# A change to a kernel

A Trainium2 kernel in raw Bass. Each change is traced through the code before it is run; then its result is given, and at the end why.

## The inputs

From the reference program:

~~~python
D_MODEL = 1024
BATCH = 1
SEQ = 256
DEPTH = 1
GRID_W = 64
CTX_LEN = 256
N_HEADS = 4
D_KEY = D_MODEL // 2
D_VAL = D_MODEL
HEAD_K = D_KEY // N_HEADS
HEAD_V = D_VAL // N_HEADS
DECAY_RANK = 16
DECAY_TAU = 16.0
CHUNK = 64
D_CONV = D_MODEL
CONV_W = 3
D_FF = ((-(-8 * D_MODEL // 3)) + 255) // 256 * 256
EPS = 1e-6
IN_SPLITS = (D_KEY, D_KEY, D_VAL, D_VAL, 2 * DECAY_RANK, D_CONV, D_CONV, D_CONV, D_MODEL, D_MODEL)
N_IN = sum(IN_SPLITS)
Q_BLOCK = 128
D_FF_2 = 2816
FFN_RES_WEIGHT = 0.5
ADA_SUBLAYERS = 3
ADA_WIDTH = ADA_SUBLAYERS * 3 * D_MODEL
MLA_HEADS = 8
MLA_Q_RANK = 256
MLA_KV_RANK = 128
MLA_NOPE = 64
MLA_ROPE = 32
MLA_V = 64
ROPE_THETA = 10000.0
CA_HEADS = 8
CA_HEAD_DIM = 64
CA_LEFT_CHUNKS = 8
CA_BAND = CA_LEFT_CHUNKS + 1
MAX_REL_DIST = 256
CA_WIDTH = CA_HEADS * CA_HEAD_DIM
MLA_OUT_WIDTH = MLA_HEADS * MLA_V
W_IN_COLS = MLA_Q_RANK + MLA_KV_RANK + MLA_ROPE + 3 * CA_WIDTH + 2 * D_MODEL
NEG_INF = -1e30
_drawn_inputs = setup_inputs
def setup_inputs(seed=0):
    out = dict(first_inputs(seed))
    for name, value in second_inputs(seed + 1).items():
        if name != "x":
            out[name + "_2"] = value
    return out
def setup_inputs(seed=0):
    import zlib
    import numpy as np
    out = dict(_drawn_inputs(seed))
    spreads = {}
    factors = {'ctx': 2.909,
     'c_ctx': 4.092,
     'b_ada': 4.261,
     'g_mix': 6.292,
     'w_dec_up': 3.168,
     'b_dec': 38.377,
     'g_head': 64.0,
     'g_ffn': 29.118,
     'g_final': 2.794,
     'mla_q_norm_2': 8.0,
     'mla_kv_norm_2': 3.252,
     'rel_bias_2': 4.617,
     'ffn2_norm_2': 3.999}
    for name, (base, spread) in spreads.items():
        noise = np.random.default_rng([zlib.crc32(name.encode()), seed]).standard_normal(out[name].shape)
        drawn = base * np.exp(spread * noise) if base else spread * noise
        out[name] = __import__('jax').numpy.asarray(drawn.astype(out[name].dtype))
    for name, factor in factors.items():
        out[name] = (out[name] * factor).astype(out[name].dtype)
    return out
~~~

## The kernel

This version passes the check below. Parts that the changes do not touch are left out, as marked.

~~~python
import math
from contextlib import ExitStack
import concourse.bass as bass
from concourse import mybir
F32 = mybir.dt.float32
F32R = mybir.dt.float32r
U32 = mybir.dt.uint32
I32 = mybir.dt.int32
ALU = mybir.AluOpType
ACT = mybir.ActivationFunctionType
AX = mybir.AxisListType
P = 128
D = 1024
T = 256
TT = T // P
KD = D // P
EPS = 1e-6
H1, HK, HV = 4, 128, 256
RANK = 16
CH = 64
NC = T // CH
DFF = 2816
NF = DFF // 256
H2 = 8
NOPE, ROPE, VD = 64, 32, 64
HR = ROPE // 2
QH = NOPE + ROPE
NEG = -1e30
QR, KVR = 256, 128
UC = 256
RING = 3
# ... lines 32 to 38 left out
P2 = ([("ql", 0), ("kl", 0), ("cq", 0), ("cq", 1), ("uq", 0), ("ck", 0), ("ck", 1), ("ukv", 0), ("cv", 0), ("cv", 1)]
      + [(s, n) for s in ("ga2", "gb2") for n in range(4)]
      + [("bra", n) for n in range(2)] + [("brb", n) for n in range(2)] + [("out2", n) for n in range(4)])
N1, N2, NFF = len(P1), len(P2), 3 * NF
# ... lines 43 to 49 stand in the diff
TOKEN_MAJOR = ("v", "g", "mix_out", "ql", "kl", "cv", "out2")
# ... lines 51 to 57 stand in the diff
        elif kind in ("bra", "brb"):
            b = [4, 5] if m % 2 == 0 else [6, 7]
# ... lines 60 to 71 left out
    for kind, _ in plan:
        if kind in DVE_EVACS:
# ... lines 74 to 81 left out
JOBS = []
# ... lines 83 to 85 left out
NJ = len(JOBS)
ADA = []
# ... lines 88 to 91 left out
NADA1, NADAF = 20, 10
# ... lines 93 to 95 left out
GATE_UNITS = [0, 20, 24, 36, 48]
NORM_UNITS = {2: (4, 8), 3: (12, 16), 4: (28, 32), 5: (40, 44)}
VEC = {"g_mix": 0, "g_ffn": 8, "ffn1_norm_2": 16, "mix_norm_2": 24, "ffn2_norm_2": 32,
       "b_dec": 40, "w_conv": 48, "mla_q_norm_2": 72, "mla_kv_norm_2": 74}
NVEC = 75
BROWS = 48 + 72
ADA1_STEP = {2 * n + 3: n for n in range(NADA1)}
ADA2_STEP = {2 * n + 1: n for n in range(12)}
def build(nc, a, out, stop=9):
    LIMIT = {1: N1 + 2, 2: N1 + NFF + 2, 3: BASE_P2 + 2, 4: BASE_P2 + N2 + 2}.get(stop, UNITS)
    with ExitStack() as ctx:
        def sb(name, shape, dt=F32):
            return ctx.enter_context(nc.sbuf_tensor(name, shape, dt))
        def sem(name):
            return ctx.enter_context(nc.semaphore(name))
        X = sb("X", [P, TT, D])
        raw = [sb(f"raw{i}", [P, KD * UC]) for i in range(RING)]
        whi = [sb(f"whi{i}", [P, KD * UC], F32R) for i in range(RING)]
        wlo = [sb(f"wlo{i}", [P, KD * UC], F32R) for i in range(RING)]
        ada_raw = sb("ada_raw", [P, KD, UC])
        A_hi = sb("A_hi", [P, KD, T], F32R)
        A_lo = sb("A_lo", [P, KD, T], F32R)
        B_hi = sb("B_hi", [P, KD, T], F32R)
        B_lo = sb("B_lo", [P, KD, T], F32R)
        KB = 256
        arena = sb("arena", [P, 87 * KB])
        ones = sb("ones", [P, P])
        bank = [ctx.enter_context(nc.psum_tensor(f"bank{i}", [P, 512], F32)) for i in range(8)]
# ... lines 124 to 133 left out
        ident = at(85, P)
# ... lines 135 to 142 left out
        vec = cols(80)
        bcol = cols(BROWS)
        c3 = cols(KD, 3)
        shift = cols(2, KD)
        scale = cols(2, KD)
# ... lines 148 to 153 left out
        mhalf = cols(4)
        cos = cols(TT, HR)
        sin = cols(TT, HR)
        acc = at(0, 20 * UC)
        GR = at(20, D)
        ada0 = [at3(8 * j, KD, UC) for j in range(8)]
        ctxX = at3(64, TT, D)
        craw = at3(81, 3, KD)
# ... lines 162 to 168 stand in the diff
        v_c = at3(32, TT, D)
# ... lines 170 to 182 left out
        S = [at3(68, 2, HV), at3(70, 2, HV)]
# ... lines 184 to 198 left out
        sF = at(40, 512)
        hF = at(42, 512)
# ... lines 201 to 214 left out
        U = at(72, 2048)
# ... lines 216 to 234 left out
        hi_ready = sem("hi_ready")
        lo_ready = sem("lo_ready")
        unit_used = sem("unit_used")
# ... lines 238 to 240 left out
        dve_chain = sem("dve_chain")
        pool_chain = sem("pool_chain")
        ada_landed = sem("ada_landed")
        ada_mac = sem("ada_mac")
        start_ada = [sem(f"start_ada{j}") for j in range(8)]
        c_in = sem("c_in")
        c_silu = sem("c_silu")
        vec_in = sem("vec_in")
        x_in = [sem("x_in0"), sem("x_in1")]
        dec_in = sem("dec_in")
        xr_in = sem("xr_in")
# ... lines 252 to 260 stand in the diff
        as_done = sem("as_done")
# ... lines 262 to 266 left out
        xn_done = sem("xn_done")
        tr_done = sem("tr_done")
        h_done = sem("h_done")
        hhi_done = sem("hhi_done")
        hlo_done = sem("hlo_done")
# ... lines 272 to 276 left out
        scan_done = sem("scan_done")
# ... lines 278 to 297 left out
        vlo_done = sem("vlo_done")
# ... lines 299 to 302 left out
        onlo_done = sem("onlo_done")
        mg_done = sem("mg_done")
        mghi_done = sem("mghi_done")
# ... lines 306 to 311 stand in the diff
        lat_n = sem("lat_n")
# ... lines 313 to 325 left out
        jt_sb = sem("jt_sb")
# ... lines 327 to 331 left out
        olo_done = sem("olo_done")
# ... lines 333 to 341 left out
        evac_sem = {"act": act_evac, "dve": dve_evac}
# ... lines 343 to 349 stand in the diff
            w1, w2 = a["w_in"][0], a["w_in_2"][0]
            first = {"dd": (w1, DD0), "k": (w1, K0), "v": (w1, V0), "q": (w1, Q0), "g": (w1, G0), "cb": (w1, CB0),
# ... lines 352 to 374 left out
        def _(sp):
            def load_unit(u, kind, n):
# ... lines 377 to 380 left out
                sp.dma_start(dst, src).then_inc(landed[ring(u)], 16)
            def load_ada(n):
                if n:
                    sp.wait_ge(ada_mac, KD * n)
                sp.dma_start(ada_raw[:], ada_source(n)).then_inc(ada_landed, 16)
            def load_ffn(f):
                w_in, w_out = ffn_w[f]
                u0 = BASE_FFN[f]
# ... lines 389 to 411 stand in the diff
                sp.dma_start(craw[:, s, :], src.rearrange("(p k) -> p k", k=KD)).then_inc(c_in, 16)
            for j in range(8):
                sp.dma_start(ada0[j], a["w_ada"][0].rearrange("(p k) n -> p k n", k=KD)[:, :, UC * j:UC * j + UC])\
                    .then_inc(start_ada[j], 16)
                if j == 3:
                    sp.dma_start(ctxX, a["ctx"].rearrange(tok, p=P)).then_inc(x_in[0], 16)
                    sp.dma_start(X[:], a["x"].rearrange(tok, p=P)).then_inc(x_in[1], 16)
# ... lines 419 to 425 stand in the diff
                if (kind, n) == ("gla_out", 0):
                    sp.wait_ge(on_done, 8)
                    sp.dma_start(Xr, a["x"].rearrange(tok, p=P)).then_inc(xr_in, 16)
            if stop >= 2:
                load_ffn(0)
                sp.wait_ge(x_ready, 2)
                for q, name in enumerate(("g_final", "final_norm_2")):
                    if q == 0:
                        sp.dma_start(finrow[q], a[name].partition_broadcast(P)).then_inc(fin_in, 16)
# ... lines 435 to 456 left out
            for t in range(TT):
                if stop >= 5:
                    sp.wait_ge(out_done, t + 1)
                    sp.dma_start(yv[:, t, :], XN[:, t, :]).then_inc(stored, 16)
                else:
                    sp.wait_ge(x_ready, 2 * stop)
                    sp.dma_start(yv[:, t, :], X[:, t, :]).then_inc(stored, 16)
            sp.wait_ge(stored, 32)
        def norm_source(n):
# ... lines 466 to 471 stand in the diff
            return {6: half, 7: 2 + half, 8: 4 + half, 9: 6 + half}.get(n2)
        def job_slot(n2, half):
# ... lines 474 to 480 left out
        def _(pool):
            n_chain = [0]
            def link(ins):
                n_chain[0] += 1
                ins.then_inc(pool_chain, 1)
                pool.wait_ge(pool_chain, n_chain[0])
# ... lines 487 to 489 left out
            def gate_bias(r):
                blk, c0 = ADA[GATE_UNITS[r]]
                b = a["b_ada"] if blk == 0 else a["b_ada_2"]
                pool.dma_start(GR, b[0, c0:c0 + D].partition_broadcast(P)).then_inc(gr_in, 16)
            def norm(n):
                for t in range(TT):
                    c = 2 * n + t
                    pool.wait_ge(sq_done, c + 1)
                    root(rstd[:, c:c + 1], ss[:, c:c + 1], D).then_inc(rstd_done, 1)
            def full_norm(q):
                for t in range(TT):
# ... lines 501 to 516 stand in the diff
            link(nc.gpsimd.affine_select(out=causal[0][:, CH:P], in_=causal[0][:, CH:P], compare_op=ALU.is_ge,
                                         fill=0.0, base=-CH, pattern=[[0, CH]], channel_multiplier=1))
            link(nc.gpsimd.affine_select(out=causal[1][:, 0:CH], in_=causal[1][:, 0:CH], compare_op=ALU.is_ge,
                                         fill=0.0, base=CH - 1, pattern=[[0, CH]], channel_multiplier=-1))
# ... lines 521 to 528 stand in the diff
                pool.wait_ge(ex_done, g + 1)
                lo, edge = (slice(0, T - 1), slice(T - 1, T)) if d == 0 else (slice(1, T), slice(0, 1))
# ... lines 531 to 569 left out
        def _(act):
            n_chain = [0]
            def link(ins):
                n_chain[0] += 1
                ins.then_inc(act_chain, 1)
                act.wait_ge(act_chain, n_chain[0])
            def run(o, i, f=ACT.Copy, **kw):
                return nc.scalar.activation(o, i, f, **kw)
            def split(u, i=0):
                if isinstance(i, int) and u + 3 * i >= LIMIT:
# ... lines 580 to 586 stand in the diff
                    if n < 2:
# ... lines 588 to 592 left out
                    src = (ctxX if n == 0 else X)[:, t, :]
                    run(junk, src, ACT.Square, accum_out=ss[:, 2 * n + t:2 * n + t + 1]).then_inc(sq_done, 1)
            def modulate(n):
# ... lines 596 to 611 stand in the diff
                b = BANKS1[u]
                act.wait_ge(unit_used, u + 1)
                two = slice(2 * n, 2 * n + 2)
                b3 = [bank[x][:].rearrange("p (m t) -> p m t", m=2) for x in b]
                if kind == "dd":
                    run(ddT[:, 0], b3[0][0:RANK])
                    run(ddT[:, 1], b3[1][0:RANK]).then_inc(act_evac, 1)
# ... lines 619 to 686 left out
            def head_squares():
                act.wait_ge(o_mm, 1)
                for t in range(TT):
# ... lines 690 to 693 left out
                                  accum_out=oss[:, j:j + 1])
# ... lines 695 to 724 stand in the diff
                act.wait_ge(ang_done, 1)
# ... lines 726 to 728 left out
                def evac2(n2):
                    kind, n = P2[n2]
                    b = BANKS2[n2]
                    act.wait_ge(unit_used, BASE_P2 + n2 + 1)
# ... lines 733 to 768 left out
                for n2 in range(N2):
# ... lines 770 to 782 left out
                    for half in range(2):
# ... lines 784 to 789 left out
                        if slot is not None and slot < NJ:
                            j = slot
                            kind, t, heads = JOBS[j]
                            K = P * (t + 1)
# ... lines 794 to 811 left out
            def merge_high(kk, m):
                g = 2 * kk + m
                act.wait_ge(ot_tr, g + 1)
# ... lines 815 to 820 stand in the diff
                src = bass.AP(tensor=v.tensor, offset=0, ap=[[P, n], [1, P]])
                act.dma_start(vrows[r0:r0 + n, :], src).then_inc(vec_in, 16)
# ... lines 823 to 841 stand in the diff
                    evac1(u - 1)
                split(u + 2)
# ... lines 844 to 872 left out
        def _(pe):
            def mm(o, l, r, start, stop, **kw):
                return nc.tensor.matmul(o, l, r, start=start, stop=stop, **kw)
            def three(o, w, x, n, stat_w, first, last, **kw):
                (wh, wl), (xh, xl) = w, x
                for j, (p, q) in enumerate(((wh, xh), (wh, xl), (wl, xh))):
# ... lines 879 to 890 stand in the diff
                        ws = ms if w0 is None else slice(w0, w0 + P)
                        w, xx = (wh[:, k, ws], wl[:, k, ws]), (x[0][:, k, :], x[1][:, k, :])
                    ins = three(o, w, xx, k, not token_major, k == 0, k == KD - 1)
                return ins
# ... lines 895 to 911 stand in the diff
                pe.wait_ge(gr_in, 16 * (r + 1))
# ... lines 913 to 916 left out
                if n is not None:
                    pe.wait_ge(ada_mac, KD * (NORM_UNITS[n][1] + 4))
# ... lines 919 to 927 left out
            def gla(slot):
# ... lines 929 to 934 left out
                q3, k3, qo3 = pair3(q_in), pair3(k_in), pair3(q_out)
# ... lines 936 to 941 stand in the diff
                            c = HK * (2 * p + h)
                            ins = mm(bank[6 + s][:, T * h:T * h + T], wdec[:, d, c:c + HK], ddT[:, 1 - s, d, :],
# ... lines 944 to 983 left out
            def scan_step(g, n):
# ... lines 985 to 994 left out
                if n < 3:
# ... lines 996 to 998 left out
                                 v_l[rows, t, v0:v0 + HV], True, True)
# ... lines 1000 to 1014 stand in the diff
                    for t in range(TT):
                        for x in range(2):
                            for k in range(2):
                                ts, cs = slice(P * t, P * t + P), slice(512 * x, 512 * x + 512)
# ... lines 1019 to 1055 stand in the diff
                        kind, t, heads = JOBS[slot]
                        K = P * (t + 1)
                        if slot:
                            pe.wait_ge(js_sb, slot)
# ... lines 1060 to 1100 left out
                for n2, (kind, n) in enumerate(P2):
                    u = BASE_P2 + n2
                    b = BANKS2[n2]
# ... lines 1104 to 1111 stand in the diff
                        wh = whi[s][:, 0:nk * w].rearrange("p (k w) -> p k w", k=nk)
                        wl = wlo[s][:, 0:nk * w].rearrange("p (k w) -> p k w", k=nk)
                        for t in range(TT):
                            ts = slice(P * t, P * t + P)
                            for x in range(2):
                                cs = slice(x * w // 2, (x + 1) * w // 2)
# ... lines 1118 to 1120 left out
                                                k == 0, k == nk - 1)
# ... lines 1122 to 1135 stand in the diff
                                            (B_hi[:, 4 * kk + k, :], B_lo[:, 4 * kk + k, :]), k, True,
# ... lines 1137 to 1146 stand in the diff
                    if kind == "ukv":
# ... lines 1148 to 1166 left out
            def after_half(n2, half, job, out_group):
# ... lines 1168 to 1184 left out
                slot = job_slot(n2, half)
                if slot is not None:
                    if slot == 0:
                        pe.wait_ge(qk_sb, 8)
                        pe.wait_ge(act_evac, EV2[P2.index(("ukv", 0))][1])
# ... lines 1190 to 1216 stand in the diff
                if kind == "gla_out" and n == 0:
# ... lines 1218 to 1235 stand in the diff
                        ins.then_inc(unit_used, 1)
# ... lines 1237 to 1263 left out
        def _(dve):
            n_chain = [0]
            def link(ins):
                n_chain[0] += 1
                ins.then_inc(dve_chain, 1)
                dve.wait_ge(dve_chain, n_chain[0])
            def tt(o, x, y, op):
                return nc.vector.tensor_tensor(o, x, y, op)
# ... lines 1272 to 1277 left out
            def rest(o, x, hi):
                return tt(o, x, hi.bitcast(F32), ALU.subtract)
# ... lines 1280 to 1293 stand in the diff
                    ins.then_inc(ada_mac, 1)
            def columns(n, b, gain, bias0, src):
                dve.wait_ge(as_mm, max(1, n))
                for s in src:
                    if n < 2:
                        v = bank[b][:, 0:32].rearrange("p (k s) -> p k s", s=2)
                        sh, sc = v[:, 0:KD, s], v[:, KD:2 * KD, s]
                    else:
                        sh, sc = bank[b][:, 0:KD], bank[b][:, KD:2 * KD]
                    tt(shift[:, s, :], sh, bcol[:, bias0:bias0 + KD], ALU.add)
                    link(tt(scale[:, s, :], sc, bcol[:, bias0 + KD:bias0 + 2 * KD], ALU.add))
                    ins = stt(scale[:, s, :], scale[:, s, :], 1.0, vec[:, gain:gain + KD], ALU.add, ALU.mult)
                ins.then_inc(as_done, 1)
# ... lines 1307 to 1312 left out
            def norm(n):
                src, dst = (ctxX if n == 0 else X), norm_source(n)
                for t in range(TT):
                    c = 2 * n + t
                    dve.wait_ge(rstd_done, c + 1)
                    ts(dst[:, t, :], src[:, t, :], rstd[:, c:c + 1], None, ALU.mult).then_inc(xn_done, 1)
# ... lines 1319 to 1324 left out
            def evac1(u):
# ... lines 1326 to 1369 left out
                elif kind == "gla_out":
                    T = (T0, T1)[n % 2]
# ... lines 1372 to 1381 left out
            def residual(u, n, b, count, old):
                T = (T0, T1)[n % 2].rearrange("p (t d) -> p t d", t=TT)
# ... lines 1384 to 1388 left out
                tt(T, bank[b][:].rearrange("p (t d) -> p t d", t=TT), g, ALU.mult).then_inc(dve_evac, 1)
# ... lines 1390 to 1394 left out
            def gla(slot):
                g, r = divmod(slot, 8)
# ... lines 1397 to 1402 stand in the diff
                        for h in range(2):
# ... lines 1404 to 1453 left out
            def norm_heads():
                dve.wait_ge(gh_in, 16)
                for t in range(TT):
                    dve.wait_ge(orstd_done, t + 1)
                    for h in range(H1):
                        stt(on[:, t, HV * h:HV * h + HV], bank[2 * t + h // 2][:, HV * (h % 2):HV * (h % 2) + HV],
# ... lines 1460 to 1475 stand in the diff
                        n1 = NADA1 + NADAF * f
# ... lines 1477 to 1503 stand in the diff
                    link(ins)
                    for x in range(2):
                        cs = slice(512 * x, 512 * x + 512)
# ... lines 1507 to 1525 left out
            def second():
# ... lines 1527 to 1624 left out
                for n2 in range(N2):
# ... lines 1626 to 1657 left out
                    if n2 in ADA2_STEP:
                        n = ADA_P2 + ADA2_STEP[n2]
                        p = UC * ada_pos(n)
                        adapt(n, 0, acc[:, p:p + UC], ADA[n][0])
# ... lines 1662 to 1669 stand in the diff
            split(1)
# ... lines 1671 to 1687 left out
            if stop >= 2:
                norm(2)
                norm_low(2)
# ... lines 1691 to 1700 stand in the diff
                norm(5)
                norm_low(5)
                ffn(2)
def turn_parts():
    left, parts = 2 * math.pi, []
    for _ in range(4):
        e = math.floor(math.log2(left))
        step = 2.0 ** (e - 7)
# ... lines 1709 to 1733 left out
~~~

## The check

Each version is built for the chip and then run in the instruction-level simulator with its race detector on. The run must end, and the outputs must be finite and agree with the reference within bounds. A version can fail by a data race, a semaphore race, a deadlock, NaN or inf, wrong values, a read of memory that it has not written, or a refusal by the build. The simulator fills memory that was never written with NaN and refuses most reads of bytes that still belong to an earlier tile.

## Change 1, to the kernel above

~~~diff
--- before.py
+++ after.py
@@ -43,7 +43,6 @@
 BASE_P1 = 0
 BASE_FFN = [N1, N1 + NFF, N1 + 2 * NFF + N2]
 BASE_P2 = N1 + 2 * NFF
-ADA_RUNS = [[(0, 4), (4, 10)], [(0, 10)], [(0, 10)]]
 UNITS = N1 + 3 * NFF + N2
 DUAL = ("dd", "k", "v")
 GLA_U0, GLA_U1 = P1.index(("cb", 0)), P1.index(("conv_out", 3))
@@ -51,7 +50,9 @@
 def unit_banks(base, plan):
     banks, held, before = [], {}, []
     for n, (kind, m) in enumerate(plan):
-        if kind in DUAL:
+        if n == 0:
+            b = [1, 7] if kind == "dd" else [0]
+        elif kind in DUAL:
             b = [4, 5] if n % 2 == 0 else [6, 7]
         elif kind in ("uq", "ukv"):
             b = [0, 1, 2, 3]
@@ -162,7 +163,6 @@
         vrows = at(82, P)
         brows = at(82.5, P)
         c_e = at3(83, 3, KD)
-        arow = ada_raw[0:2, :, :].rearrange("p a b -> p (a b)")
         ddT = arena[0:RANK, 20 * KB:24 * KB].rearrange("p (s d t) -> p s d t", s=2, d=2)
         v_l = at3(24, TT, D)
         on = v_l
@@ -252,9 +252,8 @@
         u_in = sem("u_in")
         pos_in = sem("pos_in")
         gr_in = sem("gr_in")
+        ident_done = sem("ident_done")
         consts = sem("consts")
-        ada0_mm = sem("ada0_mm")
-        ada0_row = sem("ada0_row")
         vec_tr = sem("vec_tr")
         vec_done = sem("vec_done")
         as_mm = sem("as_mm")
@@ -306,6 +305,7 @@
         mglo_done = sem("mglo_done")
         silu_done = sem("silu_done")
         prod_done = sem("prod_done")
+        half_down = sem("half_down")
         fhi_done = sem("fhi_done")
         flo_done = sem("flo_done")
         lat_rs = sem("lat_rs")
@@ -343,7 +343,23 @@
         def ring(u):
             return u % RING
         def landings(u, i=0):
-            return 16 * (u // RING + 1) + 16 * i
+            return lin(16, i, 16 * (u // RING + 1))
+        def lin(a, i, b):
+            if isinstance(i, tuple):
+                return i[0] * (3 * a) + (a * i[1] + b)
+            return a * i + b
+        def feed_forward_steps(eng, f, step):
+            first = 1
+            if f == 0:
+                for i in range(1, 4):
+                    step(i, i)
+                first = 4
+            end = NF - 1 if f < 2 else NF - 4
+            with eng.Fori(0, (end - first) // 3) as j:
+                for m in range(3):
+                    step((j, first + m), first + m)
+            for i in range(end, NF - 1):
+                step(i, i)
         def cview(w, c0, n=UC):
             return w.rearrange("(k p) n -> p k n", p=P)[:, :, c0:c0 + n]
         def unit_source(kind, n):
@@ -389,23 +405,27 @@
                 w_in = w_in.rearrange("(k p) n -> p k n", p=P)
                 w_out = w_out.rearrange("(k p) n -> p k n", p=P)
                 def load(u, i, src, k):
-                    sp.wait_ge(lo_ready, 3 * i + (u - RING + 1))
+                    sp.wait_ge(lo_ready, lin(3, i, u - RING + 1))
                     sp.dma_start(raw[ring(u)][:].rearrange("p (k w) -> p k w", k=k), src)\
                         .then_inc(landed[ring(u)], 16)
+                def piece(a, i, b, n):
+                    if isinstance(i, tuple):
+                        return bass.ds(lin(a, i, b), n)
+                    return slice(a * i + b, a * i + b + n)
+                def step(i, m):
+                    load(u0 + 2, i, w_in[:, :, piece(UC, i, UC, UC)], KD)
+                    load(u0 + 3, i, w_in[:, :, piece(UC, i, DFF + UC, UC)], KD)
+                    load(u0 + 4, i, w_out[:, piece(2, i, 0, 2), :], 2)
+                    if f < 2:
+                        n0 = NADA1 + NADAF * f
+                        blk, c0 = ADA[n0 + m]
+                        w = (a["w_ada"] if blk == 0 else a["w_ada_2"])[0].rearrange("(p k) n -> p k n", k=KD)
+                        sp.wait_ge(ada_mac, lin(KD, i, KD * n0))
+                        sp.dma_start(ada_raw[:], w[:, :, piece(UC, i, c0 - UC * m, UC)]).then_inc(ada_landed, 16)
                 load(u0, 0, w_in[:, :, 0:UC], KD)
                 load(u0 + 1, 0, w_in[:, :, DFF:DFF + UC], KD)
-                for i0, i1 in ADA_RUNS[f]:
-                    with sp.Fori(i0, i1) as i:
-                        load(u0 + 2, i, w_in[:, :, bass.ds(UC * i + UC, UC)], KD)
-                        load(u0 + 3, i, w_in[:, :, bass.ds(UC * i + (DFF + UC), UC)], KD)
-                        load(u0 + 4, i, w_out[:, bass.ds(2 * i, 2), :], 2)
-                        if f < 2:
-                            n0 = NADA1 + NADAF * f
-                            blk, c0 = ADA[n0 + i0]
-                            w = (a["w_ada"] if blk == 0 else a["w_ada_2"])[0].rearrange("(p k) n -> p k n", k=KD)
-                            sp.wait_ge(ada_mac, KD * i + KD * n0)
-                            sp.dma_start(ada_raw[:], w[:, :, bass.ds(UC * i + (c0 - UC * i0), UC)])\
-                                .then_inc(ada_landed, 16)
+                step(0, 0)
+                feed_forward_steps(sp, f, step)
                 load(u0 + 3 * NF - 1, 0, w_out[:, 2 * (NF - 1):2 * NF, :], 2)
             for s, name in enumerate(("c", "c_ctx", "c_2")):
                 src = a[name] if name == "c_ctx" else a[name].rearrange("o n -> (o n)")
@@ -419,7 +439,6 @@
             for u, (kind, n) in enumerate(P1):
                 load_unit(u, kind, n)
                 if u == 3:
-                    sp.wait_ge(as_mm, 1)
                     load_ada(0)
                 if u >= 8 and u % 2 == 0 and (u - 6) // 2 < NADA1:
                     load_ada((u - 6) // 2)
@@ -466,6 +485,8 @@
             return ctxX if n == 0 else X[:] if n == 1 else XN
         def norm_dest(n):
             return (B_hi, B_lo) if n == 0 else (A_hi, A_lo)
+        def norm_bank(n, b):
+            return {0: (0, 1, 2, 3), 1: (4, 5, 6, 0)}.get(n, (4, 5, 6, 7))[b]
         def norm_fp32(n):
             return HF1[n] if n < 2 else HF
         def head_group(n2, half):
@@ -501,16 +522,18 @@
                     c = 12 + 2 * q + t
                     pool.wait_ge(fsq_done, 2 * q + t + 1)
                     root(rstd[:, c:c + 1], ss[:, c:c + 1], D).then_inc(frs_done, 1)
+            nc.gpsimd.memset(mhalf, -0.5)
+            link(nc.gpsimd.memset(ident, 0.0))
+            nc.gpsimd.affine_select(out=ident, in_=ident, compare_op=ALU.not_equal, fill=1.0, base=0,
+                                    pattern=[[-1, P]], channel_multiplier=1).then_inc(ident_done, 1)
+            norm(0)
+            norm(1)
             nc.gpsimd.memset(one, 1.0)
-            nc.gpsimd.memset(mhalf, -0.5)
             nc.gpsimd.memset(ones[:], 1.0)
             nc.gpsimd.memset(ones256, 1.0)
-            nc.gpsimd.memset(ident, 0.0)
             nc.gpsimd.memset(causal[0], 1.0)
             nc.gpsimd.memset(causal[1], 1.0)
             link(nc.gpsimd.memset(msk64, 1.0))
-            link(nc.gpsimd.affine_select(out=ident, in_=ident, compare_op=ALU.not_equal, fill=1.0, base=0,
-                                         pattern=[[-1, P]], channel_multiplier=1))
             for d, sgn in ((0, 1), (1, -1)):
                 link(nc.gpsimd.affine_select(out=causal[d], in_=causal[d], compare_op=ALU.is_ge, fill=0.0, base=0,
                                              pattern=[[sgn, P]], channel_multiplier=-sgn))
@@ -521,8 +544,6 @@
             nc.gpsimd.memset(msk64.rearrange("p (c j) -> p c j", j=CH)[:, :, 0:1], 0.0).then_inc(consts, 1)
             pool.dma_start(ghb, a["g_head"][0].partition_broadcast(P)).then_inc(gh_in, 16)
             pool.dma_start(wdec, a["w_dec_up"][0].rearrange("d r n -> r d n")).then_inc(dec_in, 16)
-            norm(0)
-            norm(1)
             for g in range(4):
                 d, p, order = gla_pass(g)
                 kc3, EX = kTc[:, 2 * p:2 * p + 2, :], pair3(k_ctx)
@@ -580,7 +601,7 @@
                     return
                 act.wait_ge(landed[ring(u)], landings(u, i))
                 if not isinstance(i, int) or u + 3 * i >= RING:
-                    act.wait_ge(unit_used, 3 * i + (u - RING + 1))
+                    act.wait_ge(unit_used, lin(3, i, u - RING + 1))
                 run(whi[ring(u)][:], raw[ring(u)][:]).then_inc(hi_ready, 1)
             def squares(n):
                 for t in range(TT):
@@ -596,16 +617,18 @@
                 s = 1 if n == 0 else 0
                 h, (hi, lo) = norm_fp32(n), norm_dest(n)
                 act.wait_ge(as_done, max(1, n))
-                for b in range(4):
+                for b in range(5):
                     g = 4 * n + b
-                    act.wait_ge(tr_done, g + 1)
-                    for kk in range(2):
-                        k = 2 * b + kk
-                        ins = run(h[:, k, :], bank[4 + b % 2][:, kk * T:kk * T + T], ACT.Identity,
-                                  bias=shift[:, s, k:k + 1], scale=scale[:, s, k:k + 1])
-                    ins.then_inc(h_done, 1)
-                    act.wait_ge(h_done, g + 1)
-                    run(hi[:, 2 * b:2 * b + 2, :], h[:, 2 * b:2 * b + 2, :]).then_inc(hhi_done, 1)
+                    if b < 4:
+                        act.wait_ge(tr_done, g + 1)
+                        for kk in range(2):
+                            k = 2 * b + kk
+                            ins = run(h[:, k, :], bank[norm_bank(n, b)][:, kk * T:kk * T + T], ACT.Identity,
+                                      bias=shift[:, s, k:k + 1], scale=scale[:, s, k:k + 1])
+                        ins.then_inc(h_done, 1)
+                    if b:
+                        act.wait_ge(h_done, g)
+                        run(hi[:, 2 * b - 2:2 * b, :], h[:, 2 * b - 2:2 * b, :]).then_inc(hhi_done, 1)
             def evac1(u):
                 kind, n = P1[u]
                 eng, count = EV1[u]
@@ -695,30 +718,26 @@
                     ins.then_inc(osq_done, 1)
             def ffn(f):
                 u0, n0 = BASE_FFN[f], NF * f
-                def silu(i, u):
-                    act.wait_ge(unit_used, 3 * i + (u + 1))
-                    run(sF, bank[4][:], ACT.Silu).then_inc(silu_done, 1)
+                def silu(i, u, b):
+                    act.wait_ge(unit_used, lin(3, i, u + 1))
+                    run(sF, bank[b][:], ACT.Silu).then_inc(silu_done, 1)
                 def high(i, u):
-                    act.wait_ge(unit_used, 3 * i + u)
-                    act.wait_ge(prod_done, i + (n0 + 1))
+                    act.wait_ge(unit_used, lin(3, i, u))
+                    act.wait_ge(prod_done, lin(1, i, n0 + 1))
                     run(B_hi[:, 0:2, :].rearrange("p a b -> p (a b)"), hF).then_inc(fhi_done, 1)
+                def step(i, m):
+                    silu(i, u0, 4)
+                    high(i, u0 + 2)
+                    for k in range(3):
+                        split(u0 + 4 + k, i)
                 split(u0 + 2)
                 split(u0 + 3)
-                silu(0, u0 + 1)
+                silu(0, u0 + 1, 0)
                 high(0, u0 + 2)
                 for k in range(3):
                     split(u0 + 4 + k)
-                def body(i):
-                    silu(i, u0)
-                    high(i, u0 + 2)
-                    for k in range(3):
-                        split(u0 + 4 + k, i)
-                end = NF - 1 if f < 2 else NF - 2
-                with act.Fori(1, end) as i:
-                    body(i)
-                for i in range(end, NF - 1):
-                    body(i)
-                silu(NF - 1, u0)
+                feed_forward_steps(act, f, step)
+                silu(NF - 1, u0, 4)
                 high(NF - 1, u0 + 2)
                 split(u0 + 3 * NF + 1)
             def second():
@@ -815,6 +834,8 @@
                 k = 4 * kk + 2 * m
                 b = bank[6] if kk == 0 else bank[m]
                 run(B_hi[:, k:k + 2, :], b[:].rearrange("p (m t) -> p m t", m=2)).then_inc(ohi_done, 1)
+            act.wait_ge(c_in, 48)
+            run(c3.rearrange("p k s -> p s k"), craw, ACT.Silu).then_inc(c_silu, 1)
             for name, r0 in VEC.items():
                 v = a[name]
                 n = math.prod(v.shape) // P
@@ -823,19 +844,14 @@
             for name, r0, n in (("b_ada", 0, 48), ("b_ada_2", 48, 72)):
                 src = bass.AP(tensor=a[name].tensor, offset=0, ap=[[P, n], [1, P]])
                 act.dma_start(brows[r0:r0 + n, :], src).then_inc(vec_in, 16)
-            act.wait_ge(c_in, 48)
-            run(c3.rearrange("p k s -> p s k"), craw, ACT.Silu).then_inc(c_silu, 1)
+            act.wait_ge(vec_tr, 1)
+            run(vec[:, 0:NVEC], bank[6][:, 0:NVEC])
+            run(bcol, bank[6][:, P:P + BROWS]).then_inc(vec_done, 1)
             squares(0)
             squares(1)
-            for j, src in ((0, vec[:, 0:NVEC]), (1, bcol)):
-                act.wait_ge(vec_tr, j + 1)
-                run(src, bank[6 + j][:, 0:src.shape[1]]).then_inc(vec_done, 1)
-            for b in range(4):
-                act.wait_ge(ada0_mm, b + 1)
-                run(arow[:, 512 * b:512 * b + 512], bank[b][0:2, :]).then_inc(ada0_row, 1)
-            split(0)
             modulate(0)
             modulate(1)
+            split(0)
             split(1)
             for u in range(N1):
                 if u:
@@ -879,12 +895,14 @@
                     l, r = (p, q) if stat_w else (q, p)
                     ins = mm(o, l, r, first and j == 0, last and j == 2, **kw)
                 return ins
-            def product(u, o, x, half, token_major, w0=0):
+            def product(u, o, x, half, token_major, w0=None, parts=None):
                 s = ring(u)
                 wh = whi[s][:].rearrange("p (k w) -> p k w", k=KD)
                 wl = wlo[s][:].rearrange("p (k w) -> p k w", k=KD)
                 ms = slice(P * half, P * half + P)
                 for k in range(KD):
+                    if parts and k % 2 == 0:
+                        pe.wait_ge(parts[0], parts[1] + k // 2 + 1)
                     if token_major:
                         w, xx = (wh[:, k, :], wl[:, k, :]), (x[0][:, k, ms], x[1][:, k, ms])
                     else:
@@ -895,17 +913,20 @@
             A, B = (A_hi, A_lo), (B_hi, B_lo)
             def norm(n):
                 src = norm_source(n)
-                pe.wait_ge(xn_done, 2 * n + 2)
-                for b in range(4):
-                    g = 4 * n + b
-                    if g >= 2:
-                        pe.wait_ge(h_done, g - 1)
-                    for kk in range(2):
-                        for t in range(TT):
+                for t in range(TT):
+                    pe.wait_ge(xn_done, 2 * n + t + 1)
+                    for b in range(4):
+                        if n == 1 and t == 0 and b == 2:
+                            pe.wait_ge(vec_done, 1)
+                        if n == 1 and t == 0 and b == 3:
+                            pe.wait_ge(h_done, 1)
+                        for kk in range(2):
                             k = 2 * b + kk
                             c = T * kk + P * t
-                            ins = nc.tensor.transpose(bank[4 + b % 2][:, c:c + P], src[:, t, P * k:P * k + P], ident)
-                    ins.then_inc(tr_done, 1)
+                            ins = nc.tensor.transpose(bank[norm_bank(n, b)][:, c:c + P], src[:, t, P * k:P * k + P],
+                                                      ident)
+                        if t == TT - 1:
+                            ins.then_inc(tr_done, 1)
             def gate_and_columns(r, n, b):
                 g0 = GATE_UNITS[r]
                 pe.wait_ge(ada_mac, KD * (g0 + 4))
@@ -936,6 +957,7 @@
                 if r == 0:
                     if g == 0:
                         pe.wait_ge(dec_in, 16)
+                        pe.wait_ge(consts, 1)
                         pe.wait_ge(act_evac, EV1[6][1])
                     for s in range(2):
                         for h in range(2):
@@ -1000,15 +1022,15 @@
                     ins.then_inc(kv_mm, 1)
             def ffn(f):
                 u0, n0 = BASE_FFN[f], NF * f
-                Bf = (B_hi, B_lo)
-                def up(u, i, b):
-                    pe.wait_ge(lo_ready, 3 * i + (u + 1))
+                def up(u, i, b, parts=None):
+                    pe.wait_ge(lo_ready, lin(3, i, u + 1))
                     for half in range(2):
-                        ins = product(u, bank[b][:, T * half:T * half + T], A, half, False, None)
+                        ins = product(u, bank[b][:, T * half:T * half + T], A, half, False, None,
+                                      parts if half == 0 else None)
                     ins.then_inc(unit_used, 1)
                 def down(u, i, first, last):
-                    pe.wait_ge(lo_ready, 3 * i + (u + 1))
-                    pe.wait_ge(flo_done, i + (n0 + 1))
+                    pe.wait_ge(lo_ready, lin(3, i, u + 1))
+                    pe.wait_ge(flo_done, lin(1, i, n0 + 1))
                     s = ring(u)
                     wh = whi[s][:].rearrange("p (k w) -> p k w", k=2)
                     wl = wlo[s][:].rearrange("p (k w) -> p k w", k=2)
@@ -1019,37 +1041,24 @@
                                 ins = three(bank[2 * t + x][:], (wh[:, k, cs], wl[:, k, cs]),
                                             (B_hi[:, k, ts], B_lo[:, k, ts]), k, False,
                                             first and k == 0, last and k == 1, skip_group_check=True)
+                        if last and t == 0:
+                            ins.then_inc(half_down, 1)
                     ins.then_inc(unit_used, 1)
-                pe.wait_ge(hlo_done, 4 * (2 + f + (f == 2)) + 4)
-                up(u0, 0, 4)
-                up(u0 + 1, 0, 5)
-                pe.wait_ge(prod_done, n0 + 1)
-                up(u0 + 2, 0, 4)
-                up(u0 + 3, 0, 5)
-                down(u0 + 4, 0, True, False)
-                with pe.Fori(1, NF - 1) as i:
-                    pe.wait_ge(prod_done, i + (n0 + 1))
+                def step(i, m):
+                    pe.wait_ge(prod_done, lin(1, i, n0 + 1))
                     up(u0 + 2, i, 4)
                     up(u0 + 3, i, 5)
                     down(u0 + 4, i, False, False)
+                up(u0, 0, 0, (hlo_done, 4 * (2 + f + (f == 2))))
+                up(u0 + 1, 0, 1)
+                up(u0 + 2, 0, 4)
+                up(u0 + 3, 0, 5)
+                pe.wait_ge(prod_done, n0 + 1)
+                down(u0 + 4, 0, True, False)
+                feed_forward_steps(pe, f, step)
                 pe.wait_ge(prod_done, n0 + NF)
                 gate_and_columns((1, 2, 4)[f], (3, 4, None)[f], 4)
-                last_down(u0, n0)
-            def last_down(u0, n0):
-                u = u0 + 3 * NF - 1
-                pe.wait_ge(lo_ready, u + 1)
-                pe.wait_ge(flo_done, n0 + NF)
-                s = ring(u)
-                wh = whi[s][:].rearrange("p (k w) -> p k w", k=2)
-                wl = wlo[s][:].rearrange("p (k w) -> p k w", k=2)
-                for t in range(TT):
-                    for x in range(2):
-                        for k in range(2):
-                            ts, cs = slice(P * t, P * t + P), slice(512 * x, 512 * x + 512)
-                            ins = three(bank[2 * t + x][:], (wh[:, k, cs], wl[:, k, cs]),
-                                        (B_hi[:, k, ts], B_lo[:, k, ts]), k, False, False, k == 1,
-                                        skip_group_check=True)
-                ins.then_inc(unit_used, 1)
+                down(u0 + 2, NF - 1, False, True)
             def second():
                 def job(slot):
                     if slot < NJ:
@@ -1104,8 +1113,6 @@
                     s = ring(u)
                     pe.wait_ge(lo_ready, u + 1)
                     wait_banks(n2, BEFORE2[n2], EV2)
-                    if n2 == 0:
-                        pe.wait_ge(hlo_done, 4 * 4 + 4)
                     if kind in ("uq", "ukv"):
                         k0, nk, w = (0, 2, 768) if kind == "uq" else (2, 1, 1024)
                         pe.wait_ge(lat_lo, 1)
@@ -1122,14 +1129,14 @@
                         ins.then_inc(unit_used, 1)
                     elif kind in ("bra", "brb"):
                         kk = kind == "brb"
-                        if n == 0:
-                            pe.wait_ge(olo_done, 4 if kk else 2)
-                            if not kk:
-                                pe.wait_ge(jt_sb, NJ)
+                        if n == 0 and not kk:
+                            pe.wait_ge(jt_sb, NJ)
                         wh = whi[s][:].rearrange("p (k w) -> p k w", k=4)
                         wl = wlo[s][:].rearrange("p (k w) -> p k w", k=4)
                         for m in range(4):
                             for k in range(4):
+                                if m == 0 and n == 0 and k % 2 == 0:
+                                    pe.wait_ge(olo_done, 2 * kk + k // 2 + 1)
                                 cs = slice(P * m, P * m + P)
                                 ins = three(bank[b[m // 2]][:, T * (m % 2):T * (m % 2) + T],
                                             (wh[:, k, cs], wl[:, k, cs]),
@@ -1137,10 +1144,11 @@
                                             k == 0, k == 3)
                         ins.then_inc(unit_used, 1)
                     else:
-                        if kind == "out2" and n == 0:
-                            pe.wait_ge(mglo_done, 8)
                         for half in range(2):
-                            ins = product(u, bank[b[0]][:, T * half:T * half + T], A, half, kind in TOKEN_MAJOR, None)
+                            first = {"ql": (hlo_done, 4 * 4), "out2": (mglo_done, 4)}
+                            parts = first.get(kind) if n == 0 and half == 0 else None
+                            ins = product(u, bank[b[0]][:, T * half:T * half + T], A, half, kind in TOKEN_MAJOR, None,
+                                          parts)
                             if half:
                                 ins.then_inc(unit_used, 1)
                             after_half(n2, half, job, out_group)
@@ -1190,27 +1198,20 @@
                     job(slot)
                     if slot in (13, 14):
                         out_group(0, slot - 13)
+            pe.wait_ge(ident_done, 1)
+            pe.wait_ge(vec_in, 16 * (len(VEC) + 2))
+            nc.tensor.transpose(bank[6][:, 0:NVEC], vrows[0:NVEC, :], ident[0:NVEC, 0:NVEC])
+            nc.tensor.transpose(bank[6][:, P:P + BROWS], brows[0:BROWS, :], ident[0:BROWS, 0:BROWS]).then_inc(vec_tr, 1)
             pe.wait_ge(c_silu, 1)
             for j in range(8):
                 if j == 4:
-                    pe.wait_ge(consts, 1)
-                    pe.wait_ge(vec_in, 16 * (len(VEC) + 2))
-                    nc.tensor.transpose(bank[6][:, 0:NVEC], vrows[0:NVEC, :], ident[0:NVEC, 0:NVEC])\
-                        .then_inc(vec_tr, 1)
-                    nc.tensor.transpose(bank[7][:, 0:BROWS], brows[0:BROWS, :], ident[0:BROWS, 0:BROWS])\
-                        .then_inc(vec_tr, 1)
+                    norm(0)
                 pe.wait_ge(start_ada[j], 16)
-                for k in range(KD):
-                    ins = mm(bank[j // 2][0:2, UC * (j % 2):UC * (j % 2) + UC], c3[:, k, 0:2], ada0[j][:, k, :],
-                             k == 0, k == KD - 1)
-                if j % 2:
-                    ins.then_inc(ada0_mm, 1)
-            pe.wait_ge(ada0_row, 4)
-            pe.wait_ge(vec_done, 2)
-            for k in range(16):
-                ins = nc.tensor.transpose(bank[6][:, 2 * k:2 * k + 2], arow[:, P * k:P * k + P], ident[0:2, 0:2])
+                for m in range(2 * j, 2 * j + 2):
+                    for k in range(KD):
+                        ins = mm(bank[7][:, 2 * m:2 * m + 2], ada0[j][:, k, P * (m % 2):P * (m % 2) + P],
+                                 c3[:, k, 0:2], k == 0, k == KD - 1)
             ins.then_inc(as_mm, 1)
-            norm(0)
             norm(1)
             for u, (kind, n) in enumerate(P1):
                 b = BANKS1[u]
@@ -1218,18 +1219,19 @@
                     gate_and_columns(0, 2, 3)
                 pe.wait_ge(lo_ready, u + 1)
                 wait_banks(u, BEFORE1[u], EV1)
-                if u == 0:
-                    pe.wait_ge(hlo_done, 8)
-                if kind == "conv_out":
-                    pe.wait_ge(vlo_done, 4)
-                if kind == "gla_out":
-                    pe.wait_ge(onlo_done, 4)
-                if kind == "mix_out":
-                    pe.wait_ge(mglo_done, 4)
                 x = B if kind in ("conv_out", "gla_out") else A
+                if kind == "dd":
+                    for x, low in ((1, 0), (0, 4)):
+                        for half in range(2):
+                            ins = product(u, bank[b[x]][:, T * half:T * half + T], (A, B)[x], half, False, RANK * half,
+                                          (hlo_done, low))
+                    ins.then_inc(unit_used, 1)
+                    continue
                 for half in range(2):
-                    w0 = RANK * half if kind == "dd" else None
-                    ins = product(u, bank[b[0]][:, T * half:T * half + T], x, half, kind in TOKEN_MAJOR, w0)
+                    w0 = None
+                    first = {"conv_out": (vlo_done, 0), "gla_out": (onlo_done, 0), "mix_out": (mglo_done, 0)}
+                    parts = first.get(kind) if n == 0 and half == 0 else None
+                    ins = product(u, bank[b[0]][:, T * half:T * half + T], x, half, kind in TOKEN_MAJOR, w0, parts)
                     if kind in DUAL:
                         ins = product(u, bank[b[1]][:, T * half:T * half + T], B, half, kind in TOKEN_MAJOR, w0)
                     if half:
@@ -1280,14 +1282,14 @@
             def split(u, i=0):
                 if isinstance(i, int) and u + 3 * i >= LIMIT:
                     return
-                dve.wait_ge(hi_ready, 3 * i + (u + 1))
+                dve.wait_ge(hi_ready, lin(3, i, u + 1))
                 rest(wlo[ring(u)][:], raw[ring(u)][:], whi[ring(u)][:]).then_inc(lo_ready, 1)
             def adapt(n, i, dst, blk):
                 s = 0 if blk == 0 else 2
-                dve.wait_ge(ada_landed, 16 * i + 16 * (n + 1))
+                dve.wait_ge(ada_landed, lin(16, i, 16 * (n + 1)))
                 for k in range(KD):
                     if k:
-                        dve.wait_ge(ada_mac, KD * i + (KD * n + k))
+                        dve.wait_ge(ada_mac, lin(KD, i, KD * n + k))
                         ins = stt(dst, ada_raw[:, k, :], c3[:, k, s:s + 1], dst, ALU.mult, ALU.add)
                     else:
                         ins = ts(dst, ada_raw[:, k, :], c3[:, k, s:s + 1], None, ALU.mult)
@@ -1397,6 +1399,8 @@
                 if g >= 4:
                     return
                 d, p, order = gla_pass(g)
+                if slot == 0:
+                    dve.wait_ge(consts, 1)
                 if r == 0:
                     for s, M, E in ((0, k_in, k_ctx), (1, q_out, k_out)):
                         dve.wait_ge(z_abs, 2 * g + s + 1)
@@ -1460,16 +1464,16 @@
                             orstd[:, 4 * t + h:4 * t + h + 1], ghb, ALU.mult, ALU.mult).then_inc(on_done, 1)
             def ffn(f):
                 u0, n0 = BASE_FFN[f], NF * f
-                def hidden(i):
-                    dve.wait_ge(silu_done, i + (n0 + 1))
-                    if not isinstance(i, int) or i + n0:
-                        dve.wait_ge(flo_done, i + n0)
-                    tt(hF, sF, bank[5][:], ALU.mult).then_inc(prod_done, 1)
-                    dve.wait_ge(fhi_done, i + (n0 + 1))
+                def hidden(i, b):
+                    dve.wait_ge(silu_done, lin(1, i, n0 + 1))
+                    if i != 0 or n0:
+                        dve.wait_ge(flo_done, lin(1, i, n0))
+                    tt(hF, sF, bank[b][:], ALU.mult).then_inc(prod_done, 1)
+                    dve.wait_ge(fhi_done, lin(1, i, n0 + 1))
                     rest(B_lo[:, 0:2, :].rearrange("p a b -> p (a b)"), hF,
                          B_hi[:, 0:2, :].rearrange("p a b -> p (a b)")).then_inc(flo_done, 1)
-                def body(i, i0):
-                    hidden(i)
+                def step(i, m):
+                    hidden(i, 5 if m else 1)
                     split(u0 + 4, i)
                     split(u0 + 5, i)
                     if f < 2:
@@ -1477,27 +1481,25 @@
                         if isinstance(i, int):
                             dst = acc[:, UC * (NADAF * f + i):UC * (NADAF * f + i) + UC]
                         else:
-                            dst = acc[:, bass.ds(UC * i + UC * NADAF * f, UC)]
-                        adapt(n1, i, dst, ADA[n1 + i0][0])
+                            dst = acc[:, bass.ds(lin(UC, i, UC * NADAF * f), UC)]
+                        adapt(n1, i, dst, ADA[n1 + m][0])
                     split(u0 + 6, i)
                 split(u0 + 2)
                 split(u0 + 3)
-                body(0, 0)
-                for i0, i1 in (((1, 4), (4, NF - 1)), ((1, NF - 1),), ((1, NF - 2),))[f]:
-                    with dve.Fori(i0, i1) as i:
-                        body(i, i0)
-                if f == 2:
-                    body(NF - 2, 0)
-                hidden(NF - 1)
-                split(u0 + 3 * NF + 1)
+                step(0, 0)
+                feed_forward_steps(dve, f, step)
+                hidden(NF - 1, 5)
                 r, n, q = ((1, 3, 0), (2, 4, None), (4, None, 1))[f]
                 gate_row(r)
                 if n is not None:
                     gain = VEC[{3: "ffn1_norm_2", 4: "mix_norm_2"}[n]]
                     columns(n, 4, gain, bias_col(n), (0,))
                 dve.wait_ge(gr_done, r + 1)
-                dve.wait_ge(unit_used, u0 + 3 * NF)
                 for t in range(TT):
+                    if t == 0:
+                        dve.wait_ge(half_down, f + 1)
+                    else:
+                        dve.wait_ge(unit_used, u0 + 3 * NF)
                     for x in range(2):
                         cs = slice(512 * x, 512 * x + 512)
                         ins = stt(yF[2 * t + x], bank[2 * t + x][:], 0.5 if f else 1.0, GR[:, cs], ALU.mult, ALU.mult)
@@ -1662,8 +1664,8 @@
                 evac2(N2 - 1)
             norm(0)
             norm(1)
-            dve.wait_ge(vec_done, 2)
-            columns(0, 6, VEC["g_mix"], 0, (0, 1))
+            dve.wait_ge(vec_done, 1)
+            columns(0, 7, VEC["g_mix"], 0, (0, 1))
             split(0)
             norm_low(0)
             norm_low(1)
@@ -1691,10 +1693,12 @@
                 ffn(0)
             if stop >= 3:
                 norm(3)
+                split(BASE_FFN[1] + 1)
                 norm_low(3)
                 ffn(1)
             if stop >= 4:
                 norm(4)
+                split(BASE_P2 + 1)
                 norm_low(4)
                 second()
             if stop >= 5:
~~~

### Trace

1. Hunks in order.
 - `ADA_RUNS` is removed. `unit_banks` gives unit 0 banks [1,7] (`dd`) or [0] (`ql`). `arow` is removed.
 - Semaphores: `ada0_mm` and `ada0_row` go; `ident_done` and `half_down` come.
 - `lin` and `feed_forward_steps` are new; loops become trips of three steps.
 - SP: `load_ffn` is rewritten, and the `as_mm` wait before `load_ada(0)` goes.
 - `norm_bank` is new. Pool builds `ident` first and runs `norm(0)`, `norm(1)` before the other constants.
 - ACT: `modulate` is pipelined, ffn `silu` takes a bank, and the prologue is reordered.
 - PE: `product` gets `parts`; `norm`, `ffn`, `bra`/`brb`, `ql`/`out2`, the prologue and `dd` change; `gla` waits `consts`.
 - DVE: `lin` counts, a bank for `hidden`, a `half_down` wait, `columns(0, 7, ...)`, and a moved split after `norm(3)` and `norm(4)`.

2. Loop arithmetic. NF = 11.
 - f=0: steps 0, 1, 2, 3, then first=4, end=10, two trips: 4..6, 7..9.
 - f=1: step 0, then three trips: 1..9.
 - f=2: end=7, two trips: 1..6, then integers 7, 8, 9.
 - Every step 0..9 occurs once on each engine. For tuple (j, i0), `i[0] * (3 * a) + (a * i[1] + b)` equals a(3j+i0)+b; at f=0, j=1, m=6 that is step 9.
 - In `hidden`, `i != 0` is true for a tuple, so the flo wait stays.
 - Only the integer branch of `split` tests LIMIT. For f=2 the step reaching unit u0+33 = UNITS is 9, an integer, so it is skipped on ACT and DVE alike.

3. Ada pieces. The old f=0 run broke at index 4. Do the trips mix blocks? The loop covers 4..9, all in the old run (4,10), and steps 1..3 are integers. The column start is UC*i + c0 - UC*m, which for the tuple is c0 + 3*UC*j, contiguous as in the old run. `w_in` at step 9 reads 2560..2816 = DFF. Closed.

4. Prologue: can it deadlock?
 - Pool writes mhalf and ident, then increments `ident_done`; its `norm(0)` waits for `sq_done`.
 - ACT does silu and the vec DMAs, waits for `vec_tr`, then does the squares.
 - PE waits for `ident_done` and `vec_in` 16*11, transposes (`vec_tr`), waits for `c_silu`, runs j=0..3, then `norm(0)` waits for `xn_done` 1, 2.
 - DVE `norm(0)` waits for `rstd_done`, from Pool, from the squares. No cycle.
 - PE `norm(1)` waits for `h_done` 1: modulate(0) needs `as_done`, from DVE `columns(0)`, from `as_mm`, which PE increments before `norm(1)`.
 - ACT runs `split(0)` after both modulates, while DVE sits in `split(0)` before `norm_low(0)`. Do the modulates need `norm_low`? They wait for `as_done`, `tr_done` and `h_done` only, and `HF1[n]` differs per n. Closed.

5. New ada0 product. `bank[7][:, 2 * m:2 * m + 2]`, m=0..15, fills columns 0..31. The stationary operand is 128 by 128, the moving one is `c3[:, k, 0:2]`; both are F32 in SBUF with K on partitions. `columns` views 0:32 as (k s) with s=2, so column 2m+s is row block m for conditioning s, which matches. Each m starts its own group; by the Trainium skill's PSUM page a first matmul clears bits, not data, and the groups run one after another, so earlier pairs survive.

6. PSUM in the prologue.
 - Bank 6 holds vec columns 0..74 and bcol columns 128..247; ACT reads both before `vec_done`, and PE waits for `vec_done` before norm(1) b=2 (bank 6).
 - Norm(1) b=3 reuses bank 0, guarded by `h_done` 1, which follows ACT's read of bank 0.
 - DVE reads bank 7 in `columns`; `dd` writes bank 7 only after `hlo_done` 1, which comes from DVE after `columns`.
 - `dd` writes bank 1 after `hlo_done` 5, past modulate(0)'s read of it.
 - `(A, B)[x]` with x=1 uses B, the context, filled by `hlo_done` 1..4, and lands in b[1], read as `ddT[:, 1]`. `x` is rebound, but `continue` leaves and the next unit sets it again.

7. Constants. PE used to wait for `consts` before everything. Who reads causal, msk64, `ones` or `one` early?
 - PE waits in `gla` at g=0, r=0 before the first decay matmul, and DVE waits at slot 0. ACT's decay work consumes that matmul, so it follows.
 - `ones` in `gate_and_columns(0, 2, 3)` comes at `gla_out`, after the gla slots on the same queue.
 - `root` needs mhalf, written before the linked memset. The body of `root` is left out.
 - `ident` is guarded by `ident_done`.
 - The dropped `as_mm` wait protected `arow` inside `ada_raw`; `arow` is gone, and ada_raw's first writer is now that DMA.

8. `modulate`: at b=1..4 it waits for `h_done` 4n+b, so blocks 0..b-1 are done, and it casts block b-1. hhi counts stay 4 per norm. PE increments `tr_done` only at t=1, once per bank, so ACT's `g + 1` fits.

9. Norms 2..5 on banks 4..7 have no h_done wait. Could a bank still be in use? Each transpose waits for `xn_done`, which DVE issues after the previous phase's residual; for n=3 that follows `hidden(10)`, `gate_row`, `columns` and the yF reads. ACT's bank 4 reads precede `prod_done`. What `gate_row` reads is left out, but DVE queue order covers its own reads.

10. FFN start. PE `up(u0,0,0)` waits for hlo_done 8+1..8+4 (f=0), 12+.. (f=1), 20+.. (f=2): the right norms. All of half 0 passes before banks 4, 5 are written, so modulate's reads are over.
 - `silu(0, u0+1, 0)` waits for unit_used u0+2 and reads bank 0; `hidden(0, 1)` reads bank 1. `down` writes banks 0..3 only after `prod_done` n0+1, so both reads are finished.
 - Step 1: silu waits for u0+4 (unit u0+3 finished), and PE waits for prod_done n0+2 before rewriting bank 4. `high(1)` waits for u0+5, after down 0 has read B.
 - PE runs four ups ahead. DVE splits u0+2 and u0+3 before `hidden(0)`; ACT splits both before `silu`, and split(u0+3) needs only unit u0 used. No cycle.

11. Last down: `down(u0 + 2, NF - 1, ...)` waits for lo_ready u0+33 and flo_done n0+11, the same as the removed `last_down`. `half_down` rises once per f, on t=0's last matmul. DVE then reads banks 0, 1 while PE writes 2, 3. Different banks do not collide by the same PSUM page, and matmuls finish in program order by the tensor-engine page.

12. Moved DVE split. The removed `split(u0 + 3 * NF + 1)` equals BASE_FFN[1]+1 for f=0 and BASE_P2+1 for f=1, both now made after the norm and before `norm_low`. For f=2 it exceeded LIMIT. Split order and lo_ready counts hold; ACT's hi half waits only for unit_used.

13. `parts` elsewhere: `ql` goes to hlo_done 20, `out2` to mglo_done 8, conv/gla/mix to 4, all on the first half of n=0; the totals equal the old waits. `bra` waits for olo_done 1, 2 and `brb` for 3, 4, matching `k = 4 * kk + 2 * m`. Do vlo, onlo and mglo rise in k-pair order? The increments are mostly left out; four rises over eight k fit pairs. The new unit-0 banks pass through `BEFORE1`/`BEFORE2`, whose bookkeeping body is partly left out.

14. Weighing. Nothing printed fails. The riskiest new access is PE's transpose into bank 0 for norm(1) while ACT drains norm(0); `pe.wait_ge(h_done, 1)` closes it. The residue is the unseen order of the vlo/onlo/mglo increments and the bank bookkeeping. The forecast is a pass.

Verdict before the run: it passes the check (chance of passing: 80 in 100).

### Result

The version passed the check.

## Why change 1 passed

A near version failed with a data race:

~~~text
RaceCondition: Single-core race (core 0)
READ(arena) without proper synchronization with prior op WRITE(arena) which is Pool instruction #27, but this READ is only synchronized with Pool instructions through #26.
Prior Instruction I-722 :  PL Memset wait:S[pool_chain]>=10 out=[dt.float32@arena_set+18432:[[22272, 128], [64, 8]]] mode=Const constant=0  update:S[consts]++1
[cut]
~~~

From that version to this one:

~~~diff
--- before.py
+++ after.py
@@ -958,4 +958,5 @@
                     if g == 0:
                         pe.wait_ge(dec_in, 16)
+                        pe.wait_ge(consts, 1)
                         pe.wait_ge(act_evac, EV1[6][1])
                     for s in range(2):
@@ -1399,4 +1400,6 @@
                     return
                 d, p, order = gla_pass(g)
+                if slot == 0:
+                    dve.wait_ge(consts, 1)
                 if r == 0:
                     for s, M, E in ((0, k_in, k_ctx), (1, q_out, k_out)):
~~~

The decisive place is the order between Pool's last constant write and its first readers. The passing kernel before the change had PE execute `pe.wait_ge(consts, 1)` at `j == 4` of the prologue, so PE's later work followed all the constants. The change removes that wait and moves `norm(0)` and `norm(1)` ahead of most constants. In its place stand `pe.wait_ge(consts, 1)` before the first decay matmul and, on DVE, `if slot == 0:` `dve.wait_ge(consts, 1)`.

The near version differs only by lacking these two waits. Its message names Pool #27, the strided memset of zero that increments `consts`; this matches the printed write to `msk64`. The READ's synchronization reaches only #26.

Likely the reader is a DVE or PE instruction in `gla`: the message is cut before naming it. A wait on `dec_in` would not cover the memset, since Pool issues that DMA after it without waiting for its completion. Which of the two waits alone would suffice is not run.

The rule is in the message: a read must be synchronized with the completion of the prior write. The Trainium skill agrees that engines run independently and meet only through semaphores.

The trace in hindsight. The forecast was right, and step 7 decided it: it asked who reads the constants early and closed that with both `consts` waits. One false phrase there: "PE used to wait for `consts` before everything". The old wait stood at `j == 4`, after the `c_silu` wait and four matmul groups, j=0..3. Step 12's "ACT's hi half waits only for unit_used" is also false: ACT's `split` first executes `act.wait_ge(landed[ring(u)], landings(u, i))`, and step 10's "needs only unit u0 used" leaves out the same wait.

Step 14 ranked bank 0 riskiest; the near run shows the `consts` order breaks when its waits go. Steps 7 (`root`), 9 (`gate_row`) and 13 (increment order, bank bookkeeping) rested partly on left-out lines. The pass settles these doubts for the simulator, not for the chip.

To carry over. When a change removes an early wait on a constants semaphore or moves constant writes later, find each engine's first read of every constant and require that it be synchronized with the completion of that constant's last write; a DMA issued after that write without waiting for its completion does not show it has completed.
